# A change to a kernel

A Trainium2 kernel in Tile. Each change is traced through the code before it is run; then its result is given, and at the end why.

## The inputs

From the reference program:

~~~python
D_MODEL = 1024
BATCH = 1
SEQ = 512
DEPTH = 2
N_MIXERS = 4
DN_ALPHA = (2.0 * DEPTH) ** 0.25
DN_BETA = (8.0 * DEPTH) ** -0.25
LN_EPS = 1e-5
GDN_HEADS = 8
GDN_DK = D_MODEL // GDN_HEADS
GDN_DV = D_MODEL // GDN_HEADS
GDN_CONV = 4
GDN_CHUNK = 64
RET_HEADS = 4
RET_DK = D_MODEL // RET_HEADS
RET_DV = 2 * D_MODEL // RET_HEADS
RET_CHUNK = 128
RET_ROPE_BASE = 10000.0
GMLP_CHUNK = 128
GMLP_WIDTH = 2 * D_MODEL
GMLP_GROUPS = 8
SB_HEADS = 16
SB_DH = D_MODEL // SB_HEADS
SB_BLOCK = 128
FFN_HIDDEN = ((8 * D_MODEL // 3 + 255) // 256) * 256
FFN_CONV = 3
F32 = jnp.float32
DEPTH_2 = 1
HG_HEADS = 4
HG_HD = 128
HG_WIDTH = HG_HEADS * HG_HD
HG_CHUNK = 64
NSA_HEADS = 8
NSA_KV_HEADS = 2
NSA_HD = 64
NSA_GROUP = NSA_HEADS // NSA_KV_HEADS
NSA_WIDTH = NSA_HEADS * NSA_HD
NSA_KV_WIDTH = NSA_KV_HEADS * NSA_HD
N_BRANCH = 3
CMP_BLOCK = 32
CMP_STRIDE = 16
CMP_HIDDEN = 256
SLC_BLOCK = 64
SLC_TOPK = 16
SLC_Q_CHUNK = 64
WIN = 512
WIN_Q_BLOCK = 128
ROPE_DIM = NSA_HD // 4
def setup_inputs(seed=0):
    out = dict(first_inputs(seed))
    for name, value in second_inputs(seed + 1).items():
        if name != "x":
            out[name + "_2"] = value
    return out
def setup_inputs(seed=0):
    import zlib
    import numpy as np
    out = dict(_drawn_inputs(seed))
    spreads = {}
    factors = {'cond_b': 8.0,
     'ada_b': 4.429,
     'ffn_conv_b': 8.0,
     'gdn_norm_w': 8.0,
     'norm1_g_2': 6.833,
     'hg_norm_g_2': 22.073,
     'q_norm_g_2': 93.804,
     'k_norm_g_2': 30.593,
     'pe_cmp_2': 200.0,
     'norm2_g_2': 20.198,
     'conv_b_2': 20.775}
    for name, (base, spread) in spreads.items():
        noise = np.random.default_rng([zlib.crc32(name.encode()), seed]).standard_normal(out[name].shape)
        drawn = base * np.exp(spread * noise) if base else spread * noise
        out[name] = __import__('jax').numpy.asarray(drawn.astype(out[name].dtype))
    for name, factor in factors.items():
        out[name] = (out[name] * factor).astype(out[name].dtype)
    return out
~~~

## The kernel

This version passes the check below. Parts that the changes do not touch are left out, as marked.

~~~python
import math
from contextlib import ExitStack
from functools import partial
from itertools import chain, product
import numpy as np
import concourse.bass as bass
import concourse.tile as tile
from concourse import mybir
from concourse._compat import with_exitstack
import concourse._compat as _compat
def _warn_once_fixed(msg, *args, **kwargs):
    kwargs.pop("level", None)
# ... lines 13 to 23 left out
OP = mybir.AluOpType
# ... lines 25 to 27 left out
T = 512
D = 1024
FF = 2816
# ... lines 31 to 105 left out
def kernel_body(ctx: ExitStack, tc: tile.TileContext, a, out: bass.AP):
# ... lines 107 to 109 left out
    class Engine:
        def __init__(self, eng):
            self.eng, self.last, self.tail = eng, None, None
        def __getattr__(self, name):
            f = getattr(self.eng, name)
            def call(*args, **kw):
                r = f(*args, **kw)
                if strict[0] == 2:
                    if self.tail is not None and self.eng is not nc.tensor:
                        nosync(r, self.tail)
                    self.tail = r
                elif strict[0] and self.last is not None:
# ... lines 122 to 125 left out
    V, A, G, PE = [Engine(e) for e in (nc.vector, nc.scalar, nc.gpsimd, nc.tensor)]
# ... lines 127 to 129 left out
    cpool = ctx.enter_context(tc.tile_pool(name="cpool", bufs=1))
    wpool = ctx.enter_context(tc.tile_pool(name="wpool", bufs=1))
    apool = ctx.enter_context(tc.tile_pool(name="apool", bufs=1))
    tpool = ctx.enter_context(tc.tile_pool(name="tpool", bufs=1))
    psum = ctx.enter_context(tc.tile_pool(name="psum", bufs=1, space=PSUM))
# ... lines 135 to 137 left out
    def act(o, i, func, **kw):
        name = SETS.get(func)
        if name is None:
            return A.activation(o, i, func, **kw)
        if table[0] != name:
            load = A.preload_act_table_set(name)
            for u in table[2]:
                nosync(load, u)
            table[:3] = [name, load, []]
        r = A.activation(o, i, func, **kw)
        nosync(r, table[1])
        table[2].append(r)
        return r
    UK = 2
    NA, NZ, NB, NT, NQ, NS = 48, 8, 3, 6, 10, 12
    def at(dt=F32, name="at"):
# ... lines 154 to 164 left out
    def mmp(name="mm"):
        return psum.tile([P, T], F32, name=name, tag="mm", bufs=4)
    def psp(name="ps"):
        return psum.tile([P, T], F32, name=name, tag="ps", bufs=4)
# ... lines 169 to 207 left out
    for half, src in ((0, vec), (1, vecb)):
        pv = psp("pv")
        for k in range(3):
            PE.transpose(pv[:, k * P:(k + 1) * P], src[:, k * P:(k + 1) * P], ident)
# ... lines 212 to 216 left out
    def wload(src, k0, nk, c0):
        raw = wpool.tile([P, UK, 256], F32, name="wr", tag="wr", bufs=4)[:, :nk]
        SP.dma_start(raw, rows(src[k0 * P:(k0 + nk) * P, c0:c0 + 256]))
        return raw
    def wunit(src, k0, nk, c0):
        raw = ahead.pop((k0, c0)) if (k0, c0) in ahead else wload(src, k0, nk, c0)
# ... lines 223 to 225 left out
        hi = wpool.tile([P, UK, 256], F32R, name="wh", tag="wh", bufs=3)[:, :nk, :n]
# ... lines 227 to 247 left out
        pace[1] = PE.matmul(ps, w[1], h[0], start=False, stop=last)
    def skew(jobs):
        for t in range(max(len(j) + u for u, j in enumerate(jobs))):
            for u in range(len(jobs)):
                if 0 <= t - u < len(jobs[u]):
                    jobs[u][t - u]()
            yield
    def dense_fm(*args, **kw):
        for _ in dense_gen(*args, **kw):
            pass
    later = []
    ALL, HALF = slice(0, T), [slice(0, T // 2), slice(T // 2, T)]
    def dense_gen(hs, src, groups, evac, feed=None, split_last=False, late_low=False, mid=None):
        if callable(hs):
            hs = hs()
        kt = len(hs) if feed is None else 8
        def products(k, cells, ts=ALL, own=False):
            h = [x[:, ts] for x in hs[k]]
            start, end = k == 0 and (own or ts.start == 0), k == kt - 1 and (own or ts.stop == T)
            if gn or not late_low:
                for c, (ps, hi, lo) in enumerate(cells):
                    mm3(ps[:, ts], (hi, lo), h, start, end)
                    if mid and not gn:
                        mid(k, c)
                return
            for ps, hi, lo in cells:
                PE.matmul(ps[:, ts], hi, h[0], start=start, stop=False)
                PE.matmul(ps[:, ts], lo, h[0], start=False, stop=False)
            for ps, hi, lo in cells:
                pace[1] = PE.matmul(ps[:, ts], hi, h[1], start=False, stop=end)
        for gn, grp in enumerate(groups):
# ... lines 279 to 285 stand in the diff
            for k0 in range(0, kt, UK):
                nk = min(UK, kt - k0)
                halves = late_low and gn == 0 and k0 == 0
                if len(hs) <= k0:
                    feed(*[k0, 0][:1 + halves])
                quiet[0] = apart or (late_low and gn == 0)
                units = [partial(wunit, src, k0, nk, g[0]) for g in grp]
                us = first_units(units) if halves else [u() for u in units]
                hold[:] = []
                if apart and k0 >= kt - 2 * UK:
                    held += [(k0 + k, us[0][0][:, k], us[0][1][:, k]) for k in range(nk)]
                    continue
                for u, ts in enumerate(HALF if halves or apart else [ALL]):
                    if u and halves:
                        feed(k0, 1)
                        hold[:] = [table[7], table[4]]
                    for k in range(nk):
                        products(k0 + k, [(pss[u if apart else gi][n], hi[:, k, n * P:n * P + P],
                                           lo[:, k, n * P:n * P + P])
                                          for gi, (hi, lo) in enumerate(us) for n in range(2)], ts, apart)
                for x in later:
                    x[0] -= 1
                while later and later[0][0] <= 0:
                    later.pop(0)[1]()
                yield
            if held:
                for u, ts in enumerate(HALF):
                    for n in range(2):
                        for k, hi, lo in held:
                            products(k, [(pss[u][n], hi[:, n * P:n * P + P], lo[:, n * P:n * P + P])], ts, True)
                        while later:
                            later.pop(0)[1]()
                        evac(grp[0][1] * 2 + n, pss[u][n], ts)
                yield
                continue
            for _ in skew([evac(g[1] * 2 + n, pss[gi][n]) or [] for gi, g in enumerate(grp) for n in range(2)]):
                pass
    def dense_tm(hs, src, cols, evac, feed=None):
        kt = len(hs) if feed is None else 8
        ps = [psp("mmt") if feed and i in (1, 2) else mmp("mmt") for i in range(4)]
        for k0 in range(0, kt, UK):
            halves = len(hs) == k0 == 0
            if len(hs) <= k0:
                feed(*[k0, 0][:1 + halves])
            quiet[0] = bool(feed)
            units = [partial(wunit, src, k0, UK, c0) for c0 in cols]
            us = first_units(units) if halves else [u() for u in units]
            hold[:] = []
            for tiles in [[0, 1], [2, 3]] if halves else [range(4)]:
                if halves and tiles[0]:
                    feed(k0, 1)
                    hold[:] = [table[7], table[4]]
                for k, (u, (hi, lo)), i in product(range(k0, k0 + UK), enumerate(us), tiles):
                    ts = slice(i * P, (i + 1) * P)
                    o = ps[i][:, u * 256:u * 256 + 256]
                    hh, hl = hs[k][0][:, ts], hs[k][1][:, ts]
                    PE.matmul(o, hh, hi[:, k - k0], start=k + u == 0, stop=False)
                    PE.matmul(o, hh, lo[:, k - k0], start=False, stop=False)
                    pace[1] = PE.matmul(o, hl, hi[:, k - k0], start=False, stop=k == kt - 1 and u == len(us) - 1)
        for i in range(4):
            for u in range(len(cols)):
                evac[u](i, ps[i][:, u * 256:u * 256 + 256])
    def split(src, pool=None, names=("hh", "hl")):
        pool = pool or (at, at)
        hi, lo = pool[0](F32R, names[0]), pool[1](F32R, names[1])
# ... lines 351 to 360 stand in the diff
    first = []
# ... lines 362 to 368 stand in the diff
            hs += list(zip(*first))
        ts = HALF[half]
        his, los = [[x[:, ts] for x in f] for f in first]
        f = tt("hf")
        fs = [f[:, t_] for t_ in HALF]
        x0 = src(0, ts)
        table[4] = V.tensor_scalar(his[0], x0, ca(0), cb(0), op0=OP.mult, op1=OP.add)
        table[7] = act(fs[0], x0, AF.Identity, bias=cb(0), scale=ca(0))
        x1 = src(1, ts)
        act(his[1], x1, AF.Identity, bias=cb(1), scale=ca(1))
        V.tensor_sub(los[0], fs[0], his[0])
        if inner:
            inner()
        V.tensor_scalar(fs[1], x1, ca(1), cb(1), op0=OP.mult, op1=OP.add)
        table[3] = V.tensor_sub(los[1], fs[1], his[1])
    def rsqrt_newton(dst, y0, v, eps, tmp):
        V.scalar_tensor_tensor(tmp, y0, -0.5, y0, op0=OP.mult, op1=OP.mult)
        V.scalar_tensor_tensor(tmp, v, eps, tmp, op0=OP.add, op1=OP.mult)
        V.scalar_tensor_tensor(dst, tmp, 1.5, y0, op0=OP.add, op1=OP.mult)
    X = cpool.tile([P, 8, T], F32, name="X")
    ecol = cpool.tile([P, 8], F32, name="ecol")
    e2col = cpool.tile([P, 8], F32, name="e2col")
    act(e2col, col("c_2", 0, 8), AF.Silu)
    mod = [cpool.tile([P, 48], F32, name=f"mod{l}") for l in range(3)]
    def rows_to_cols(ps, nblk, dst, bias, nq=4):
        sb = tt("rowsb")
        act(sb[:, :nblk * P], ps[:, :nblk * P], AF.Copy)
        pt = psp("pt")
        for b in range(nblk):
            PE.transpose(pt[:, b * P:(b + 1) * P], sb[:, b * P:(b + 1) * P], ident)
        V.tensor_tensor(dst.rearrange("p (q b) -> p b q", b=nblk),
                        pt[:, :nblk * P].rearrange("p (b r) -> p b r", b=nblk)[:, :, 0:P:P // nq],
                        bias.rearrange("p (q b) -> p b q", b=nblk), op=OP.add)
    pc = psp("pc")
    for k in range(8):
# ... lines 404 to 410 left out
        else:
            cw = [zt(name="cw") for _ in range(2)]
            for hf in range(2):
                SP.dma_start(cw[hf], a["cond_w"][k * P:(k + 1) * P, hf * T:(hf + 1) * T])
# ... lines 415 to 437 left out
    def first_x(b):
        for k in (2 * b, 2 * b + 1):
            px = psp("px")
# ... lines 441 to 450 left out
    def first_sum(b):
        pa = psp("pa")
# ... lines 453 to 460 left out
    def first_rows(b, hs):
        pt = psp("pt")
# ... lines 463 to 469 left out
        for k in (2 * b, 2 * b + 1):
            hs.append(affine_split(X[:, k], sc1[:, k:k + 1], mod[0][:, k:k + 1]))
    sc1 = sm("sc1", 8)
    jobs, late, done, cnt, pace = [], [], [], [0], [1, None]
    def paced(ins):
        if pace[1] is not None:
# ... lines 476 to 478 left out
    def ada_jobs(w, e, m, bname, vecs):
        for v in vecs:
            for n in (2 * v, 2 * v + 1):
                acc = []
                for k0 in range(0, 8, 2):
                    jobs.append((w, e, m, bname, n, k0, acc))
    def ada_step():
        if jobs:
# ... lines 487 to 489 left out
            late.append((jobs.pop(0), aw))
        if len(late) > 1 or (late and not jobs):
            (w, e, m, bname, n, k0, acc), aw = late.pop(0)
            if k0 == 0:
                acc.append(wpool.tile([P, T], F32, name="adacc", tag="adacc", bufs=2))
# ... lines 495 to 498 left out
            if k0 == 6:
                done.append(acc[0])
                if n % 2:
                    v, ps = n // 2, psp("pad")
# ... lines 503 to 516 left out
    def out_x():
        for i in range(4):
            for hf in range(2):
                po = psp("po")
                for k in range(4):
                    PE.transpose(po[:, k * P:(k + 1) * P], X[:, hf * 4 + k, i * P:(i + 1) * P], ident)
                ob = tt("ob")
                if hf:
# ... lines 525 to 527 left out
                SP.dma_start(out[0, i * P:(i + 1) * P, hf * T:(hf + 1) * T], ob)
    def plus1(dst, src):
        V.tensor_scalar(dst, src, 1.0, None, op0=OP.add)
    def residual_norm(hs, src, gcol, more=None):
# ... lines 532 to 538 left out
        def shift():
            pm = psp("pm")
            PE.matmul(pm, ones, s1, start=True, stop=True)
            act(m0, pm, AF.Copy, scale=1.0 / 512)
            for i in range(4, 8):
                G.tensor_tensor(X[:, i], X[:, i], m0, op=OP.subtract)
        def squares(i):
# ... lines 546 to 549 left out
            if more:
                more(i, sq)
            if i:
                V.tensor_add(s2, s2, sq)
        def sums():
            for ts in HALF:
                p = st["p", ts.start] = psp("pst").rearrange("p (a t) -> p a t", a=2)
                PE.matmul(p[:, 0], ones, s1[:, ts], start=True, stop=False)
                PE.matmul(p[:, 1], ones, s2[:, ts], start=False, stop=False)
        def evac(j, ps, ts=ALL):
# ... lines 560 to 567 left out
            if j == 3:
                later.append([1, shift])
                for i in range(4):
                    later.append([2 + i, partial(squares, i)])
# ... lines 572 to 576 left out
            if j == 5:
                later.append([2, sums])
# ... lines 579 to 582 left out
            if more:
                more(j, sq, ts)
# ... lines 585 to 589 left out
        def start(half):
            ts = HALF[half]
            if not half:
                for t_, n in ((d2, "d2"), (dl, "dl"), (var, "var"), (y0, "y0"), (z, "z")):
                    t_.append(tt(n))
            p = st["p", ts.start]
            act(d2[0][:, ts], p[:, 0], AF.Square, scale=1.0 / D)
            act(dl[0][:, ts], p[:, 0], AF.Copy, scale=1.0 / D)
            V.scalar_tensor_tensor(var[0][:, ts], p[:, 1], 1.0 / D, d2[0][:, ts], op0=OP.mult, op1=OP.subtract)
            act(y0[0][:, ts], var[0][:, ts], AF.Ln, bias=eps_l)
        def sub(eng, j, ts):
            eng.tensor_tensor(X[:, j, ts], X[:, j, ts], dl[0][:, ts], op=OP.subtract)
        def estimate(half):
            ts = HALF[half]
            y, t_ = y0[0][:, ts], d2[0][:, ts]
            r = act(y, y, AF.Exp, scale=-0.5)
# ... lines 606 to 611 left out
            if not more:
# ... lines 613 to 615 left out
        def improve(half):
            ts = HALF[half]
            y, t_ = y0[0][:, ts], d2[0][:, ts]
            if not more:
# ... lines 620 to 631 left out
        dense_fm(hs, src, [[(g * 256, g)] for g in range(4)], evac, split_last=True)
# ... lines 633 to 637 left out
    def after_norm(norm, l, which, ml, sc, sh):
        (start, estimate, improve, final), y0, _ = norm
        o = (2 * l + which) * 8
        g, b = col("ln_g", o, 8), col("ln_b", o, 8)
        ca, cb = sm("ca", 8), sm("cb", 8)
        V.scalar_tensor_tensor(ca, mod[ml][:, sc * 8:sc * 8 + 8], 1.0, g, op0=OP.add, op1=OP.mult)
        V.scalar_tensor_tensor(cb, mod[ml][:, sc * 8:sc * 8 + 8], 1.0, b, op0=OP.add, op1=OP.mult)
        V.tensor_add(cb, cb, mod[ml][:, sh * 8:sh * 8 + 8])
        def affine():
            for j in range(8):
                r = G.tensor_scalar(X[:, j], X[:, j], g[:, j:j + 1], b[:, j:j + 1], op0=OP.mult, op1=OP.add)
                nosync(r, table[3])
        def scaled(j, ts=ALL):
            if j == 0:
                improve(ts.start > 0)
                return X[:, j, ts]
            if j == 1:
                final(ts.start > 0)
            r = V.tensor_mul(X[:, j, ts], X[:, j, ts], y0[:, ts])
            if j > 1:
                nosync(r, table[4])
            return X[:, j, ts]
        hs = []
        def feed(k0, half=None):
            if k0 == 0:
                strict[0] = 2
                if half:
                    estimate(1)
            feed_split(hs, k0, scaled, lambda j: ca[:, j:j + 1], lambda j: cb[:, j:j + 1], half,
                       None if half else lambda: start(1))
            strict[0] = False
            if k0 == 6:
                affine()
        return hs, feed
    def conv(ps, dst, taps, bias=None):
        K = len(taps)
        if bias is None:
            act(dst, ps, AF.Identity, scale=taps[K - 1])
        else:
            act(dst, ps, AF.Identity, scale=taps[K - 1], bias=bias)
# ... lines 678 to 688 stand in the diff
                     col("ffn_conv_b", l * 22 + j))
            def u1():
                if 8 <= j < 14:
                    if j % 2 == 0:
                        hidb[0] = bt(F32R, "ulb")
                    hl = hidb[0][:, j % 2]
                else:
                    hl = (zt if j >= 14 else at)(F32R, "ul")
                hid[j] = split(gate[j], (at, lambda *_: hl), ("uh", "ul"))
            if tag < 64:
                return [g0, lambda: act(gate[j], gate[j], AF.Silu)]
            return [lambda: V.tensor_mul(gate[j], gate[j], ps), u1]
        groups = [[(0, 0), (FF, 32)]]
        for g in range(1, 11):
            groups += [[(g * 256, g)], [(FF + g * 256, 32 + g)]]
        dense_fm(hs, a["ffn_up"][l], groups, ev, feed, late_low=True)
        g2 = gain_cols(l, 5)
        return residual_norm([hid[j] for j in range(22)], a["ffn_down"][l], g2, more)
    def gdn(hs, feed, mid):
        w = a["gdn_w_in"]
        kT, qT, zT, vt = {}, {}, {}, {}
        ssq = cpool.tile([P, 64], F32, name="ssq")
        def taps(j):
            return [col("gdn_conv_w", t_ * 24 + j) for t_ in range(4)]
        def transposed(src):
            pt = psp("ptr")
            for c in range(4):
                PE.transpose(pt[:, c * P:(c + 1) * P], src[:, c * P:(c + 1) * P], ident)
            return pt
        def ev(tag, ps):
# ... lines 719 to 745 left out
        dense_fm(hs, w, [[(1024, 0), (1280, 1), (1536, 2)], [(1792, 3)]], ev, feed, mid=mid)
        pab = mmp("pab")
        for k0 in range(0, 8, 4):
            abw = wpool.tile([P, UK, 256], F32, name="wr", tag="wr", bufs=4).rearrange(
                "p a b -> p (a b)").rearrange("p (k n) -> p k n", k=4)
# ... lines 751 to 763 left out
        act(u[:16], pab[:16], AF.Identity, bias=par[:16, 0:1], scale=misc[:16, 0:1])
        V.scalar_tensor_tensor(e1[:16], u[:16], -1.0, u[:16], op0=OP.mult, op1=OP.min)
        act(e1[:16], e1[:16], AF.Exp)
        act(e1[:16], e1[:16], AF.Ln, bias=1.0)
# ... lines 768 to 770 left out
        pab2 = psp("pab2")
# ... lines 772 to 775 left out
        gc, lb, row1, beta, egc, brg, glast, eglast, kdec, ngc = [cc[:, i] for i in range(10)]
        for dst, o in ((gc, 0), (lb, 64 + 8)):
# ... lines 778 to 782 left out
        act(beta, lb, AF.Exp)
        act(egc, gc, AF.Exp)
        pgl = psp("pgl")
# ... lines 786 to 790 left out
        def l2norm(o):
            ln = sm("lnr", 32)
            act(ln, ssq[:, o:o + 32], AF.Ln, bias=eps_r)
# ... lines 794 to 799 left out
        V.tensor_add(row1, gc, lb)
# ... lines 801 to 806 left out
        rc = qt("rc")
        for i, v in enumerate((row1, gc)):
            hi = rc[:, 32 * i:32 * i + 32]
            V.tensor_copy(hi.bitcast(F32R), v)
            V.tensor_sub(rc[:, 64 + 32 * i:96 + 32 * i], v, hi)
        prt = psp("prt")
        PE.transpose(prt[:, :P], rc, ident)
# ... lines 814 to 818 left out
        def decayed(h, lhs, rhs, roff, dst):
            pk = psp("pk")
            pr = psp("pr")
# ... lines 822 to 829 left out
            for c in range(4):
                j = h * 4 + c
                cs = slice(c * P, c * P + P)
                act(arg[:, cs], pr[:, cs], AF.Exp, bias=ngc[:, j:j + 1])
# ... lines 834 to 869 left out
        def four(f, lhs, rhs):
            pq = psp("pq")
# ... lines 872 to 910 left out
        def gated_norm(c):
# ... lines 912 to 916 left out
            def n1():
                act(ro, r2, AF.Ln, bias=eps_r)
                act(ro, ro, AF.Exp, scale=-0.5)
# ... lines 920 to 922 left out
            def scaled(h0):
                def f():
                    for h in range(h0, h0 + 2):
                        act(O[c, h], O[c, h], AF.Copy, scale=ro[:, h:h + 1])
                return f
            def turned(h0):
                def f():
                    kts["o", h0] = mmp("pto")
# ... lines 931 to 933 left out
            def gated(h):
                def f():
# ... lines 936 to 938 left out
                    if c == 3:
                        res.append(split(zT[h]))
# ... lines 941 to 944 left out
        def step(c, h):
            cs, j, h0 = slice(c * P, c * P + P), h * 4 + c, h // 4 * 4
            d = {}
            def s0():
                if h == h0 and c < 3:
                    pk = psp("pkt")
# ... lines 951 to 960 left out
                p1, p2 = mmp("sc1"), psp("sc2")
# ... lines 962 to 964 left out
                else:
# ... lines 966 to 970 left out
                    act(d["oi"], d["p"][3], AF.Copy, scale=egc[:, j:j + 1])
# ... lines 972 to 996 left out
        for t in range(len(steps) + 2):
# ... lines 998 to 1004 left out
            if t >= 9 and (t - 9) % 8 == 0:
                norms.append(gated_norm((t - 9) // 8))
# ... lines 1007 to 1012 left out
    def retention(hs, feed):
# ... lines 1014 to 1017 left out
        gam = [bt(name="gam") for _ in range(2)]
# ... lines 1019 to 1021 left out
        R, held = {}, {}
# ... lines 1023 to 1039 left out
        dense_fm(hs, w, [order[:2]] + [[o] for o in order[2:]], ev_qk, feed, late_low=True)
        AT = {}
        for h in range(4):
            tiles = [at(name="AT") for _ in range(2)]
            half = at(name="AT2") if h % 2 == 0 else half
            place = {0: tiles[0], 1: tiles[1][:, :384], 3: tiles[1][:, 384:], 2: half[:, (h % 2) * 256:(h % 2) * 256 + 256]}
            for j in range(4):
                n = T - j * P
                ps = psp("rsc")
# ... lines 1049 to 1054 left out
        def ev_v(cc):
            def f(i, ps):
                h, hf = cc // 2, cc % 2
                if hf == 0:
                    vv[i, h] = at(name="rv")
                act(vv[i, h][:, hf * 256:hf * 256 + 256], ps, AF.Copy)
# ... lines 1061 to 1070 left out
        for h in range(4):
            o = []
            st, mv, rsd, tm = sm("bst", 24), sm("bmv", 8), sm("brs", 4), sm("btm", 4)
            for i in range(4):
                po = psp("rpo")
# ... lines 1076 to 1081 left out
                o.append(oi)
            act(rsd, mv[:, 1:8:2], AF.Ln, bias=eps_r)
            act(rsd, rsd, AF.Exp, scale=-0.5)
# ... lines 1085 to 1087 left out
            for d in range(4):
                pt = psp("rpt")
# ... lines 1090 to 1093 left out
                res.append(split(g))
        return res
    def rms_split(gname, sc, sh, pr):
        ca = sm("ca", 8)
        V.scalar_tensor_tensor(ca, mod[2][:, sc * 8:sc * 8 + 8], 1.0, col(gname, 0, 8), op0=OP.add, op1=OP.mult)
        var, y0, tm = tt("var"), tt("y0"), tt("tm")
        hs = []
# ... lines 1101 to 1106 left out
        def feed(k0, half=None):
            if k0 == 0:
                ts = HALF[half]
                act(var[:, ts], pr[half], AF.Copy, scale=1.0 / D)
                act(y0[:, ts], pr[half], AF.Ln, bias=eps_r, scale=1.0 / D)
                table[6] = act(y0[:, ts], y0[:, ts], AF.Exp, scale=-0.5)
                rsqrt_newton(y0[:, ts], y0[:, ts], var[:, ts], eps_r, tm[:, ts])
            feed_split(hs, k0, row, lambda j: ca[:, j:j + 1], lambda j: mod[2][:, sh * 8 + j:sh * 8 + j + 1], half)
        return hs, feed
    def norm_norm():
        g, b = col("ln_g", 24, 8), col("ln_b", 24, 8)
        cs_ = qt("nncols")[:, :64].rearrange("p (a b) -> p a b", a=8)
        g2, gb, b2, ca, gca, bca = [cs_[:, i] for i in range(6)]
# ... lines 1120 to 1125 left out
        pc_ = psp("pnn")
# ... lines 1127 to 1134 left out
        def more(j, sq, ts=ALL):
            if j == 4:
                ada_finish()
                V.scalar_tensor_tensor(ca, mod[2][:, 8:16], 1.0, col("norm1_g_2", 0, 8), op0=OP.add, op1=OP.mult)
                V.tensor_mul(gca, ca, g)
                V.tensor_mul(bca, ca, b)
# ... lines 1141 to 1145 left out
            if j == 7:
                if ts.start == 0:
                    p.extend([mmp("pn") for _ in range(3)])
                for i in range(3):
                    PE.matmul(p[i][:, ts], ones, S[i][:, ts], start=True, stop=True)
        def finish(stats, y0, dl):
            start, estimate, _, final = stats
            y1, yy = at(name="y1"), at(name="yy")
            hs = []
            def rms(ts):
# ... lines 1156 to 1161 left out
                act(y1_, v, AF.Ln, bias=sc_[:, 3:4])
                act(y1_, y1_, AF.Exp, scale=-0.5)
                rsqrt_newton(y1_, y1_, v, sc_[:, 3:4], tm)
                V.tensor_mul(yy[:, ts], y0_, y1_)
            def row(j, f, ts):
                c = tt("nc")[:, ts]
                act(c, y1[:, ts], AF.Identity, bias=mod[2][:, j:j + 1], scale=bca[:, j:j + 1])
                V.tensor_mul(f, X[:, j, ts], yy[:, ts])
                V.scalar_tensor_tensor(f, f, gca[:, j:j + 1], c, op0=OP.mult, op1=OP.add)
            def feed(k0, half=None):
                ts = ALL if half is None else HALF[half]
# ... lines 1173 to 1178 left out
                for j in (k0, k0 + 1):
                    if not half:
                        hs.append((at(F32R, "hh"), at(F32R, "hl")))
                    f = tt("hf")[:, ts]
# ... lines 1183 to 1189 left out
            return hs, feed
        return more, finish
    def residual_gen(hs, src, gi, squares=None):
        s2 = tt("s2") if squares is not None else None
        sqs = {}
        def evac(j, ps, ts=ALL):
            V.scalar_tensor_tensor(X[:, j, ts], ps[:, ts], mod[2][:, gi * 8 + j:gi * 8 + j + 1], X[:, j, ts],
                                   op0=OP.mult, op1=OP.add)
            if squares is None:
# ... lines 1199 to 1205 left out
            if j == 5:
                def sums():
                    for t_ in HALF:
                        squares.append(psp("prms")[:, t_])
                        PE.matmul(squares[-1], ones, s2[:, t_], start=True, stop=False)
                later.append([1, sums])
            if j > 5:
                PE.matmul(squares[ts.start > 0], ones, sq[:, ts], start=False, stop=j == 7)
        return dense_gen(hs, src, [[(g * 256, g)] for g in range(4)], evac, split_last=squares is not None)
    def residual2(*args):
        for _ in residual_gen(*args):
            pass
    def ffn2(hs, feed):
        gate, hid, hidb = {}, {}, {}
        def taps(j):
            return [col("conv_w_2", t_ * 44 + j) for t_ in range(3)], col("conv_b_2", j)
        def ev(tag, ps):
            j = tag % 64
            acc = tt("facc")
            def g1():
                gate[j] = acc
                act(acc, acc, AF.Silu)
            def u2():
                if 8 <= j < 14:
                    if j % 2 == 0:
                        hidb[0] = bt(F32R, "ulb")
                    hl = hidb[0][:, j % 2]
                else:
                    hl = (zt if j >= 14 else at)(F32R, "ul")
                hid[j] = split(gate[j], (at, lambda *_: hl), ("uh", "ul"))
            if tag < 64:
                return [lambda: conv(ps, acc, *taps(j)), g1]
            return [lambda: conv(ps, acc, *taps(22 + j)),
                    lambda: G.tensor_tensor(gate[j], gate[j], acc, op=OP.mult), u2]
        groups = [[(0, 0), (FF, 32)]]
        for g in range(1, 11):
# ... lines 1242 to 1248 stand in the diff
        V.tensor_copy(posf, posi)
        inv = cst("inv")
        ang, rn, rs, rc = [cpool.tile([P, 4, 8], F32, name="rope%d" % i) for i in range(4)]
        V.tensor_tensor(ang, posf.unsqueeze(2).to_broadcast([P, 4, 8]), inv.unsqueeze(1).to_broadcast([P, 4, 8]),
                        op=OP.mult)
        magic = 12582912.0
        V.tensor_scalar(rn, ang, 1.0 / (2.0 * math.pi), magic, op0=OP.mult, op1=OP.add)
        V.tensor_scalar(rn, rn, magic, None, op0=OP.subtract)
        c1 = 6.28125
        c2 = float(np.float32(np.floor((2.0 * math.pi - c1) * 2.0 ** 19) / 2.0 ** 19))
        c3 = 2.0 * math.pi - c1 - c2
        for cv in (c1, c2, c3):
            V.scalar_tensor_tensor(ang, rn, -cv, ang, op0=OP.mult, op1=OP.add)
        V.tensor_scalar(rc, ang, math.pi / 2, None, op0=OP.add)
        V.tensor_scalar(rn, rc, math.pi, None, op0=OP.is_gt)
        V.scalar_tensor_tensor(rc, rn, -2.0 * math.pi, rc, op0=OP.mult, op1=OP.add)
        pi_ = 3.1415925
        for r_ in (ang, rc):
            V.tensor_scalar(r_, r_, pi_, -pi_, op0=OP.min, op1=OP.max)
        act(rs, ang, AF.Sin)
        act(rc, rc, AF.Sin)
        gq = cpool.tile([P, 64], F32, name="gq")
        gk = cpool.tile([P, 192], F32, name="gk")
# ... lines 1272 to 1277 stand in the diff
        paced(V.tensor_tensor(ltm, l0, l1, op=OP.max))
        V.tensor_sub(lb, l0, ltm)
        V.tensor_sub(olb, l1, ltm)
        act(lb, lb, AF.Exp)
        act(olb, olb, AF.Exp)
        V.tensor_add(olb, olb, lb)
        V.reciprocal(olb, olb)
# ... lines 1285 to 1294 stand in the diff
        def ev_h(tag, ps):
            kind, h = tag // 8, tag % 8
            if kind == 0:
                z, e = tt("hz"), tt("he")
                hk[h], hb[h] = at(name="hk"), at(name="hb")
                def s0():
                    act(z, ps, AF.Copy)
                    V.scalar_tensor_tensor(e, z, -1.0, z, op0=OP.mult, op1=OP.min)
                    act(e, e, AF.Exp)
                def s1():
                    act(e, e, AF.Ln, bias=1.0)
                    V.scalar_tensor_tensor(e, z, 0.0, e, op0=OP.min, op1=OP.subtract)
                    V.tensor_sub(hk[h], e, z)
                def s2():
                    act(hk[h], hk[h], AF.Exp, bias=lnolb[:, h:h + 1])
                    act(e, e, AF.Exp)
                def s3():
                    act(e, e, AF.Ln, bias=lb[:, h:h + 1], scale=olb[:, h:h + 1])
                    V.tensor_tensor_scan(hb[h], keep, e, 0.0, op0=OP.mult, op1=OP.add)
                return [s0, s1, s2, s3]
            elif kind == 1:
                hq[h] = at(name="hq")
                act(hq[h], ps, AF.Silu)
            else:
                hg[h] = zt(name="hg")
                act(hg[h], ps, AF.Silu)
        K, VV, Q = {}, {}, {}
        ssn = cpool.tile([P, 56], F32, name="ssn")
        rn_ = cpool.tile([P, 56], F32, name="rnn")
        ssk, ssq_, rnk, rnq = ssn[:, :24], ssn[:, 24:], rn_[:, :24], rn_[:, 24:]
        def ev_kv(br):
# ... lines 1326 to 1336 left out
                    sq = tt("nsq")
                    G.tensor_tensor(sq[:, :384], K[i][:, :384], K[i][:, :384], op=OP.mult)
                    V.tensor_reduce(ssk[:, i * 6:i * 6 + 6], sq[:, :384].rearrange("p (n d) -> p n d", d=64),
                                    axis=AX.X, op=OP.add)
            return f
        def ev_q(hf):
            def f(i, ps):
                if hf == 0:
                    Q[i] = at(name="nQ")
                act(Q[i][:, hf * 256:(hf + 1) * 256], ps, AF.Copy)
                if hf == 1:
                    sq = tt("nsq")
                    G.tensor_tensor(sq, Q[i], Q[i], op=OP.mult)
                    V.tensor_reduce(ssq_[:, i * 8:i * 8 + 8], sq.rearrange("p (n d) -> p n d", d=64),
                                    axis=AX.X, op=OP.add)
            return f
        def nsa_norm(ss, r_):
            n = ss.shape[1]
            V.tensor_scalar(ss, ss, 1.0 / 64, None, op0=OP.mult)
            act(r_, ss, AF.Ln, bias=eps_r)
            act(r_, r_, AF.Exp, scale=-0.5)
            rsqrt_newton(r_, r_, ss, eps_r, sm("ntm", n))
        def rope(x3, n, i):
            cb = rc[:, i, :].unsqueeze(1).to_broadcast([P, n, 8])
            sb = rs[:, i, :].unsqueeze(1).to_broadcast([P, n, 8])
            ts = [sm("rp%d" % u)[:, :n * 8].rearrange("p (n d) -> p n d", d=8) for u in range(4)]
            V.tensor_tensor(ts[0], x3[:, :, 0:8], cb, op=OP.mult)
            V.tensor_tensor(ts[1], x3[:, :, 8:16], sb, op=OP.mult)
            V.tensor_tensor(ts[2], x3[:, :, 8:16], cb, op=OP.mult)
            V.tensor_tensor(ts[3], x3[:, :, 0:8], sb, op=OP.mult)
# ... lines 1367 to 1372 stand in the diff
        pg = mmp("png")
        for k0 in range(0, 8, 4):
            gw = wpool.tile([P, UK, 256], F32, name="wr", tag="wr", bufs=4).rearrange(
                "p a b -> p (a b)").rearrange("p (k n) -> p k n", k=4)
            V.memset(gw, 0.0)
            SP.dma_start(gw[:, :, :24], rows(w[k0 * P:(k0 + 4) * P, 3328:3352]))
            hi, lo = split_unit(gw.rearrange("p k n -> p (k n)").rearrange("p (a b) -> p a b", a=2), 2, 256)
            hi, lo = [x.rearrange("p a b -> p (a b)").rearrange("p (k n) -> p k n", k=4) for x in (hi, lo)]
            for k in range(4):
                mm3(pg, (hi[:, k], lo[:, k]), hs[k0 + k], k0 + k == 0, k0 + k == 7)
        gz, ge = tt("ngz"), tt("nge")
        act(gz[:32], pg[:32], AF.Copy)
        dense_fm(hs, w, [[(512, 0), (768, 1)]], ev_h)
        V.scalar_tensor_tensor(ge[:32], gz[:32], -1.0, gz[:32], op0=OP.mult, op1=OP.min)
        act(ge[:32], ge[:32], AF.Exp)
        act(ge[:32], ge[:32], AF.Ln, bias=1.0)
        V.scalar_tensor_tensor(ge[:32], gz[:32], 0.0, ge[:32], op0=OP.min, op1=OP.subtract)
        act(ge[:32], ge[:32], AF.Exp)
        pgt = psp("pgt")
        for i in range(4):
            PE.transpose(pgt[:, i * 32:i * 32 + 32], ge[:32, i * P:(i + 1) * P], ident[:32, :32])
        gates = qt("gates").rearrange("p (i n) -> p i n", i=4)
        V.tensor_copy(gates, pgt[:, :128].rearrange("p (i n) -> p i n", i=4))
        V.tensor_scalar(gates[:, 0, 0:24:3], gates[:, 0, 0:24:3], misc[:, 1:2], None, op0=OP.mult)
        nsa_norm(ssk, rnk)
        bsel = qt("bsel").rearrange("p (b d) -> p b d", b=2)
        V.memset(bsel, 0.0)
        for br in range(2):
            V.memset(bsel[:, br, 2 + 2 * br:4 + 2 * br], 1.0)
        KT1 = [wpool.tile([P, 2, T], F32R, name="KT1", tag="adaw", bufs=2) for _ in range(2)]
        KT2 = [bt(F32R, "KT2") for _ in range(2)]
        xk = [[at(name="xcmp").rearrange("p (l n) -> p l n", n=64) for _ in range(2)] for _ in range(2)]
        yts = []
        for kv in range(2):
            yts.append(at(name="ycmp"))
        for i in range(4):
# ... lines 1409 to 1411 left out
            for g in range(2):
                V.tensor_tensor(k4[:, :, g, :], k4[:, :, g, :], gk.rearrange("p (b d) -> p b d", b=3), op=OP.mult)
# ... lines 1414 to 1419 left out
            pc_ = psp("pcmp")
# ... lines 1421 to 1436 left out
            for src, dst in ((kh, KT1), (kl, KT2)):
                pk = psp("pkt")
                for n in range(4):
                    PE.transpose(pk[:, n * P:(n + 1) * P], src[:, n * P:(n + 1) * P], ident)
# ... lines 1441 to 1450 left out
        for i in range(4):
            q3 = Q[i].rearrange("p (n d) -> p n d", d=64)
            V.tensor_tensor(q3, q3, b3(rnq[:, i * 8:i * 8 + 8], 64), op=OP.mult)
            V.tensor_tensor(q3, q3, gq.unsqueeze(1).to_broadcast([P, 8, 64]), op=OP.mult)
            rope(q3, 8, i)
            for g in range(2):
# ... lines 1457 to 1461 left out
                pq = psp("pqT")
# ... lines 1463 to 1466 left out
        def ev_hi(hf):
            def f(i, ps):
                if hf == 0:
                    hv[i] = at(name="hv")
                act(hv[i][:, hf * 256:hf * 256 + 256], ps, AF.Copy)
            return f
        for hf in range(2):
            dense_tm(hs, w, [1024 + hf * 256], [ev_hi(hf)])
# ... lines 1475 to 1477 left out
        def compress():
# ... lines 1479 to 1489 left out
            pw = psp("pw1")
            for k0 in range(0, 16, 2):
                raw = []
                for kv in range(2):
                    raw.append(wpool.tile([P, UK, 256], F32, name="wr", tag="wr", bufs=4))
# ... lines 1495 to 1503 left out
            ph = psp("pch")
# ... lines 1505 to 1509 left out
            for kv in range(2):
                w2.append(wpool.tile([P, UK, 256], F32, name="wr", tag="wr", bufs=4)[:, :, :128].rearrange(
# ... lines 1512 to 1515 left out
            pk2, pv2 = psp("pk2"), psp("pv2")
# ... lines 1517 to 1532 left out
        def hgrn_head(h):
# ... lines 1534 to 1538 left out
            def job(l):
# ... lines 1540 to 1548 left out
                def s1():
                    xv, = views(d[l])
                    act(xv[:, :, 1, :], xv[:, :, 1, :], AF.Exp)
                    act(xv[:, :, 0, :], xv[:, :, 0, :], AF.Exp, scale=-1.0)
# ... lines 1553 to 1556 left out
                def s3():
                    pl = d["p", l] = mmp("hpl")
# ... lines 1559 to 1566 left out
            def state():
# ... lines 1568 to 1580 left out
                def s3():
                    pt = mmp("hpt")
# ... lines 1583 to 1586 left out
                def s4():
                    pS = mmp("hpS")
# ... lines 1589 to 1598 left out
            def out():
                ss, r_, tm = sm("hss", 4), sm("hr", 4), sm("htm", 4)
                def o0():
                    d["po"] = mmp("hpo")
# ... lines 1603 to 1616 left out
                def o3():
                    act(r_, ss, AF.Ln, bias=eps_r)
                    act(r_, r_, AF.Exp, scale=-0.5)
                def o4():
                    rsqrt_newton(r_, r_, ss, eps_r, tm)
                def o5():
                    for c in range(4):
                        cs = slice(c * P, c * P + P)
                        act(d["o"][:, cs], d["o"][:, cs], AF.Copy, scale=r_[:, c:c + 1])
                def o6():
                    pt2 = mmp("hpt2")
# ... lines 1628 to 1655 left out
        mxs = [at(name="nmx") for _ in range(2)]
# ... lines 1657 to 1662 left out
        def score_stream():
            for turn, (g, i) in enumerate(turns):
# ... lines 1665 to 1671 left out
                for r0 in range(0, 4, w):
                    for br in range(2):
                        ps = mmp("nsm")
# ... lines 1675 to 1684 left out
                pc_ = mmp("nsc")
# ... lines 1686 to 1700 left out
                pm = mmp("nmt")
# ... lines 1702 to 1717 left out
        def item(g, i, b, j, den, setup):
# ... lines 1719 to 1721 left out
            def s0():
# ... lines 1723 to 1725 left out
                ps = psp("nst")
# ... lines 1727 to 1741 left out
            def s1():
                if j == 0:
                    den["po"] = psp("npo")[:, :260].rearrange("p (r d) -> p r d", r=4)
# ... lines 1745 to 1753 left out
            def s2():
# ... lines 1755 to 1758 left out
                if b == 0:
                    for r in range(4):
                        act(acc[:, r], po[:, r, :64], AF.Copy, scale=t_[:, r, b:b + 1])
# ... lines 1762 to 1768 left out
        def gather(g):
            for kt in range(2):
                pt = mmp("nog")
# ... lines 1772 to 1777 left out
                nout.append((hi, lo))
# ... lines 1779 to 1799 left out
        for n_, _ in enumerate(compress()):
            next(hd, None)
        side = chain(hd, residual_gen(lambda: [hout[h] for h in range(4)], a["w_out_2"][0], 2))
        for _ in attention(score):
            next(side, None)
        for _ in side:
            pass
        strict[0] = False
        return nout
    hs = []
    def feed(k0):
        if k0 == 0:
            first_sum(0)
            first_x(0)
            first_rows(0, hs)
    def mid(k, c):
        b = k // 2 + 1
        if b > 3:
            return
        if k % 2 == 0 and c == 0:
            first_x(b)
        elif k % 2 == 0 and c == 5:
            first_sum(b)
        elif k % 2 and c == 1:
            first_rows(b, hs)
    hs = gdn(hs, feed, mid)
    y0 = residual_norm(hs, a["gdn_w_out"], gain_cols(0, 2))
    ada_finish()
    hf = after_norm(y0, 0, 0, 0, 4, 3)
    pace[0] = 3
    ada_jobs(a["ada_w"][0], ecol, mod[0], "ada_b0", range(5, 6))
    ada_jobs(a["ada_w"][1], ecol, mod[1], "ada_b1", range(2))
    y0 = ffn(0, *hf)
    ada_finish()
    hf = after_norm(y0, 0, 1, 1, 1, 0)
    ada_jobs(a["ada_w"][1], ecol, mod[1], "ada_b1", range(2, 6))
    ada_jobs(a["w_ada_2"][0], e2col, mod[2], "b_ada_2", range(6))
# ... lines 1837 to 1846 stand in the diff
    ffn2(*rms_split("norm2_g_2", 4, 3, squares))
    out_x()
_USED = ["x", "cond_w", "ada_w", "ffn_up", "ffn_down", "gdn_w_in", "gdn_a_log", "gdn_dt_bias", "gdn_w_out",
         "ret_w_in", "ret_w_out", "positions_2", "w_ada_2", "w_in_2", "q_norm_g_2", "k_norm_g_2",
         "w_cmp1_2", "w_cmp2_2", "w_out_2", "w_up_2", "w_down_2"]
def build(inputs):
    import concourse.bacc as _bacc
    import concourse.tile as _tile
    nc = _bacc.Bacc("TRN2", target_bir_lowering=False, num_devices=1)
    inp = {n: np.ascontiguousarray(np.asarray(inputs[n])) for n in _USED}
    parts = []
    for name, k in VEC:
        v = np.asarray(inputs["ada_b"])[int(name[-1])] if name in ("ada_b0", "ada_b1") else np.asarray(inputs[name])
        parts.append(v.reshape(k, P))
    parts.append(np.zeros((VROWS - sum(k for _, k in VEC), P), np.float32))
    inp["vec"] = np.concatenate(parts, 0)
    inp["consts"], inp["imask"] = shape_constants()
    arrays, a = {}, {}
    for n, v in inp.items():
        arrays[f"in_{n}_dram"] = v
        a[n] = nc.dram_tensor(f"in_{n}_dram", v.shape, mybir.dt.from_np(v.dtype), kind="ExternalInput").ap()
    out = nc.dram_tensor("out_0_dram", (1, T, D), F32, kind="ExternalOutput").ap()
    with _tile.TileContext(nc) as tc:
        kernel_body(tc, a, out)
    return nc, arrays
def kernel(**inputs):
    from concourse.bass_utils import run_bass_kernel_spmd as _run
    nc, arrays = build(inputs)
    r = _run(nc, [arrays], core_ids=[0])
    return r.results[0]["out_0_dram"]
~~~

## The check

Each version is built for the chip and then run in the instruction-level simulator with its race detector on. The run must end, and the outputs must be finite and agree with the reference within bounds. A version can fail by a data race, a semaphore race, a deadlock, NaN or inf, wrong values, a read of memory that it has not written, or a refusal by the build. The simulator fills memory that was never written with NaN and refuses most reads of bytes that still belong to an earlier tile. Tile gives a tile its slot at its first write; tiles of one tag take their slots in the order in which the code first writes them, while other ready work may be reordered; a deadlock over slots is found when the kernel is built.

## Change 1, to the kernel above

~~~diff
--- before.py
+++ after.py
@@ -279,7 +279,7 @@
             pss = []
             apart = split_last and gn == len(groups) - 1
             for g in grp:
-                pss.append([(mmp if len(pss) < 2 else psp)() for _ in range(2)])
+                pss.append([(mmp if gn != 1 or len(groups[0]) < 2 else psp)() for _ in range(2)])
             if apart:
                 pss.append([psp() for _ in range(2)])
             held = []
@@ -351,10 +351,13 @@
         act(hi, src, AF.Copy)
         table[5] = V.tensor_sub(lo, src, hi)
         return hi, lo
-    def affine_split(src, ca, cb):
+    def affine_split(src, ca, cb, eng=None):
         hi, lo = at(F32R, "hh"), at(F32R, "hl")
         f = tt("hf")
-        act(f, src, AF.Identity, bias=cb, scale=ca)
+        if eng is A:
+            act(f, src, AF.Identity, bias=cb, scale=ca)
+        else:
+            V.tensor_scalar(f, src, ca, cb, op0=OP.mult, op1=OP.add)
         act(hi, src, AF.Identity, bias=cb, scale=ca)
         table[3] = V.tensor_sub(lo, f, hi)
         return hi, lo
@@ -362,7 +365,7 @@
     def feed_split(hs, k0, src, ca, cb, half=None, inner=None):
         if k0:
             for j in (k0, k0 + 1):
-                hs.append(affine_split(src(j), ca(j), cb(j)))
+                hs.append(affine_split(src(j), ca(j), cb(j), A if j % 2 >= 2 else None))
             return
         if half == 0:
             first[:] = [[at(F32R, "hh") for _ in range(2)], [at(F32R, "hl") for _ in range(2)]]
@@ -678,11 +681,13 @@
         for s in range(1, K):
             V.scalar_tensor_tensor(dst[:, s:], ps[:, :T - s], taps[K - 1 - s], dst[:, s:],
                                    op0=OP.mult, op1=OP.add)
-    def ffn(l, hs, feed, more=None):
+    def ffn(l, hs, feed, more=None, aside=None):
         gate = {}
         hid, hidb = {}, {}
         def ev(tag, ps):
             j = tag % 64
+            if aside and tag == 6:
+                aside()
             def g0():
                 gate[j] = tt("fgate")
                 conv(ps, gate[j], [col("ffn_conv_w", l * 66 + t_ * 22 + j) for t_ in range(3)],
@@ -1242,7 +1247,7 @@
             groups += [[(g * 256, g)], [(FF + g * 256, 32 + g)]]
         dense_fm(hs, a["w_up_2"][0], groups, ev, feed, late_low=True)
         residual2([hid[j] for j in range(22)], a["w_down_2"][0], 5)
-    def small_tables():
+    def rope_tables():
         posi = cpool.tile([P, 4], I32, name="posi")
         paced(SP.dma_start(posi, a["positions_2"].rearrange("o (i p) -> p (o i)", p=P)))
         posf = cpool.tile([P, 4], F32, name="posf")
@@ -1272,6 +1277,8 @@
         paced(SP.dma_start(gq, a["q_norm_g_2"].to_broadcast([P, 64])))
         paced(SP.dma_start(gk, a["k_norm_g_2"].rearrange("o b d -> o (b d)").to_broadcast([P, 192])))
         V.tensor_scalar(gq, gq, 0.125, None, op0=OP.mult)
+        return rs, rc, gq, gk
+    def gate_bounds():
         lbc = cpool.tile([P, 4, 4], F32, name="lbc")
         l0, l1 = col("lb_logits_2", 0, 4), col("lb_logits_2", 4, 4)
         lb, olb, lnolb, ltm = [lbc[:, i] for i in range(4)]
@@ -1285,10 +1292,10 @@
         V.tensor_mul(lb, lb, olb)
         V.tensor_scalar(olb, lb, -1.0, 1.0, op0=OP.mult, op1=OP.add)
         act(lnolb, olb, AF.Ln)
-        return rs, rc, gq, gk, lb, olb, lnolb
+        return lb, olb, lnolb
     def mixer2(hs, feed):
         w = a["w_in_2"][0]
-        rs, rc, gq, gk, lb, olb, lnolb = tables
+        rs, rc, gq, gk = tables
         imask = bt(I32, "imask").rearrange("p a (l t) -> p (a l) t", t=P)
         SP.dma_start(imask, a["imask"])
         hq, hk, hb, hg, hv = {}, {}, {}, {}, {}
@@ -1367,6 +1374,7 @@
             V.tensor_sub(x3[:, :, 0:8], ts[0], ts[1])
             V.tensor_add(x3[:, :, 8:16], ts[2], ts[3])
         dense_tm(hs, w, [2560, 2816], [ev_kv(0), ev_kv(1)], feed)
+        lb, olb, lnolb = gate_bounds()
         dense_tm(hs, w, [3072], [ev_kv(2)])
         for hf in range(2):
             dense_tm(hs, w, [2048 + hf * 256], [ev_q(hf)])
@@ -1837,10 +1845,10 @@
     hs = retention(*hf)
     y0 = residual_norm(hs, a["ret_w_out"], gain_cols(1, 2))
     hf = after_norm(y0, 1, 0, 1, 4, 3)
-    tables = small_tables()
     more, finish = norm_norm()
     pace[0] = 2
-    ys = ffn(1, *hf, more)
+    tables = []
+    ys = ffn(1, *hf, more, lambda: tables.extend(rope_tables()))
     hs = mixer2(*finish(*ys))
     squares = []
     residual2(hs, a["w_out_2"][0, T:], 2, squares)
~~~

### Trace

1. The diff, hunk by hunk.
 - `dense_gen`: the choice of PSUM tag for `pss` moves from `len(pss) < 2` to `gn != 1 or len(groups[0]) < 2`. It touches tags `mm` (bufs=4) and `ps` (bufs=4), one bank per tile.
 - `affine_split`: new `eng=None`. `f` (tag of `tt`) is written by `act` or by `V.tensor_scalar`.
 - `feed_split`: passes `A if j % 2 >= 2 else None`.
 - `ffn`: new `aside`, called in `ev` at `tag == 6`.
 - `small_tables` is split into `rope_tables` (rs, rc, gq, gk) and `gate_bounds` (lb, olb, lnolb in `lbc`).
 - `mixer2`: unpacks four tables and calls `gate_bounds()` after the first `dense_tm`.
 - Bottom: `tables = []`, filled by the lambda during `ffn(1, ...)`.

2. The tag choice, over the callers of `dense_gen`.
 - `ffn` and `ffn2`: `groups = [[(0, 0), (FF, 32)]]`, then single entries. At gn=0, `len(groups[0])` is 2 and gn != 1, so 2 x 2 = 4 `mm` tiles. At gn=1, 2 `ps` tiles. At gn=2 and later, 2 `mm` tiles each. The four slots of `mm` hold group 0.
 - `retention`: `[order[:2]] + [[o] for o in order[2:]]` has the same shape: 4 `mm`, then 2 `ps`, then 2 `mm` per group.
 - Residuals: `[[(g * 256, g)] for g in range(4)]` has `len(groups[0])` 1, so always `mm`. At gn=3 with `split_last`, 2 `mm` and 2 `ps` from the `apart` line. Same as before.
 - `ev_h`, `[[(512, 0), (768, 1)]]`: 4 `mm`. The earlier `pg` is also `mm`, but its last printed reader `act(gz[:32], pg[:32], AF.Copy)` precedes the call, so its slot can be given back.
 - `gdn`: `[[(1024, 0), (1280, 1), (1536, 2)], [(1792, 3)]]`. Group 0 has three entries. At gn=0 the condition `gn != 1` holds, so all 3 x 2 = 6 tiles come from `mmp`. The old line gave `len(pss)` 0 and 1 to `mm` (4 tiles) and 2 to `ps` (2 tiles). The new line asks for six tiles of a tag with four slots.

3. Do the six tiles of `gdn` have to live at the same time? The tiles are t0 to t5 in the order of `for gi, (hi, lo) in enumerate(us) for n in range(2)`. The call passes `mid=mid`, so `products` takes the branch for `gn or not late_low` (`late_low` is False): `for c, (ps, hi, lo) in enumerate(cells): mm3(ps[:, ts], (hi, lo), h, start, end)`. That `mid` tests `c == 5` agrees with six cells.
 - First trip, k0=0, k=0: t0, t1, t2, t3 take their first writes and the four `mm` slots. Then c=4 is the first write of t4, and it needs a fifth slot.
 - A slot comes free when t0's accessors are all done. They include its matmuls for k=1 to 7 and its evacuation.
 - The evacuation is the line `for _ in skew([evac(g[1] * 2 + n, pss[gi][n]) or [] ...])`, placed after the whole `for k0 in range(0, kt, UK)` loop. `kt` is 8 since `feed` is given.
 - Middle trip, k0=4: all six cells are accumulated again. Last trip, k0=6, k=7: `end` is true. Only then may t0 be read.
 In code order t4 waits for t0's evacuation, which comes after seven more rounds of products.

4. Could the scheduler save this by running all of t0 to t3's products first and t4's later? Tile may reorder other ready work, so code order alone does not settle it. The weights decide. `split_unit`, which `wunit` calls, writes `hi = wpool.tile([P, UK, 256], F32R, name="wh", tag="wh", bufs=3)`, one tile per entry per k0, three per trip.
 - k0=0: w0, w1, w2 fill the three slots. w2 feeds t4 and t5 only.
 - k0=2: w3, w4, w5. w3 and w4 can follow w0 and w1 once t0 to t3 have used them at k=0 and 1. w5 needs a third slot. The slots are now held by w2, w3 and w4.
 - w3 and w4 can be consumed too, by t0 to t3 at k=2 and 3, if the activations are there. That could free a slot for w5, and one further slot for w6 of k0=4, which serves t0 and t1.
 - w7 then needs another slot, but w2, w5 and w6 hold them. w6 can be consumed by t0 and t1 at k=4 and 5, and w7 takes its place; it is consumed by t2 and t3.
 - w8, the third unit of k0=4, comes next in tag order and takes the place of w7. Now w2, w5 and w8 hold all three slots, and each is read only by t4 and t5.
 - w9, the first unit of k0=6, has no slot. t0's products for k=6 and 7 read w9.
 So even the most generous reordering stops: t4 waits for t0 to be released, t0 waits for w9, w9 waits for w2, w5 or w8, and these wait for t4 or t5. This also corrects a simpler thought, that the second weight trip would already block; the cycle closes by the fourth at the latest.

5. Might the activations or `mid` break it? `mid` adds rows for later k through `first_x`, `first_sum` and `first_rows`; those use `psp` in the printed lines. They add no `mm` slot and free none of t0 to t5. Nothing printed evacuates a tile of group 0 before the loop over k0 ends. The cycle stands.

6. `affine_split` and `feed_split`. `j % 2 >= 2` is never true, so `eng` is always None and `f` is written by `V.tensor_scalar(f, src, ca, cb, ...)` with two [P, 1] scalars, both F32 columns, so their dtypes agree. `first_rows` also calls `affine_split` with three arguments, and the default covers it. `V.tensor_sub(lo, f, hi)` reads f after it is written on the same engine, and Tile tracks that dependency. ScalarE computes `scale * in + bias` with one rounding; two rounded steps on VectorE differ slightly, and `lo` is taken from f. At fp32 rounding this is far below a check on values.

7. `aside`. Up entries carry 32 + g, so their tags are 64 and above; tag 6 occurs once, from g=3, n=0. `rope_tables` runs once, before `mixer2` unpacks `rs, rc, gq, gk = tables`. Its cpool tiles are the same ones as before under bufs=1. The `Sin` calls inside the FFN go through `act`, which places a table load when the set differs.

8. `gate_bounds`. `lb`, `olb`, `lnolb` are locals of `mixer2`, read in `ev_h` closures. The printed `ev_h` call comes after `lb, olb, lnolb = gate_bounds()`. The operands keep their shapes. This closes.

9. Weighing. The tables and the affine move close. The tag choice gives `gdn`'s first group six accumulators over four slots, with a cycle through `wh` that no schedule opens. It is met at the first mixer. A wait for a slot that never comes is a cycle which the build finds, rather than stale data or a refusal over space, since the pools' sizes are unchanged. The forecast is a deadlock.

Verdict before the run: it deadlocks (chance of passing: 3 in 100).

### Result

The version deadlocked.

~~~text
DeadlockException: Deadlock detected!
Tile mm_281 (needed by I-375, InstMatmult from kernel.py::116) is waiting for a slot of tag 'mm' (without tag= or offset=, a tile's tag is its name) of pool 'psum' (bufs=4); all of that tag's slots are held by mm_277, mm_278, mm_279, mm_280.
Tile wh_609 (needed by I-611, InstActivation from kernel.py::116) is waiting for a slot of tag 'wh' (without tag= or offset=, a tile's tag is its name) of pool 'wpool' (bufs=3); all of that tag's slots are held by wh_339, wh_429, wh_525.
Tile wr_783 (needed by I-784, InstDMACopy from kernel.py::219) is waiting for a slot of tag 'wr' (without tag= or offset=, a tile's tag is its name) of pool 'wpool' (bufs=4); all of that tag's slots are held by wr_607, wr_613, wr_619, wr_765.
If the tiles on a line above must be live at the same time, raise bufs= for their tag or give some of them another tag.
  line 1882, in kernel: nc, arrays = build(inputs)
  line 1877, in build: with _tile.TileContext(nc) as tc:
~~~

## Trying a fix

Steps 2 to 4 found this fault. The message's mm_281 is t4, refused while mm_277 to mm_280 (t0 to t3) hold `mm`; wh_609 waits on three held `wh` slots, and wr_783 queues behind. The new `mmp if` condition must send a third entry to `psp`.

~~~diff
--- before.py
+++ after.py
@@ -280,5 +280,5 @@
             apart = split_last and gn == len(groups) - 1
             for g in grp:
-                pss.append([(mmp if gn != 1 or len(groups[0]) < 2 else psp)() for _ in range(2)])
+                pss.append([(mmp if len(pss) < 2 and (gn != 1 or len(groups[0]) < 2) else psp)() for _ in range(2)])
             if apart:
                 pss.append([psp() for _ in range(2)])
~~~

Group 0 of `gdn` takes four `mm` and two `ps` tiles, as in the passing kernel, so `mid` keeps two `ps` slots. Groups 1 of `ffn`, `ffn2`, `retention` and `gdn` stay in `ps`, as the change asks. The risk is there: two accumulators leave two `ps` slots for transposes, likely enough, though left-out evacuation lines and the later halves of the change have not yet been built. Chance of passing: 86 in 100.

The patched version passed the check.

The patched version passed, which confirms that group 0 of `gdn` fits as four `mm` and two `ps` tiles; it was not run on a chip. The patch cures the fault for the check. It gives up only the change's use of `mm` for a third entry, and `gdn`'s second group stays in `ps`. Excluding callers with three entries from the `ps` choice is no substitute, since the third entry also needs `psp`. The other hunks passed together with it, and no run tested one alone.

## Why change 1 failed

The rule is that tiles of one tag which must all be live until a common evacuation may not outnumber the tag's `bufs`. It comes from the code: `products` writes every cell for each k, and `evac` runs only after the loop over `k0`. Before the change, `len(pss) < 2` protected these lines, because it capped each group at two entries in `mmp` and sent a third to `psp`, whatever the caller.

On a chip. The build stops while the instructions are being ordered, so no program exists and nothing reaches a chip.

The trace in hindsight. Steps 2 to 4 decided it and hold: the count of accumulators over slots, and the walk through `wh` that rules out a rescue by reordering. Step 5 rested partly on left-out lines of `first_x`, `first_sum` and `first_rows`; the message names only tiles of group 0 as holders of `mm`, in line with it. Steps 6 to 8 named no second fault, and the patched version keeps those hunks and passes.

To carry over. When a change alters which tag a group of tiles uses, count for every caller the tiles of that tag that must be live together until their last use, including the caller with the widest group, and compare the count with `bufs`.
